# A change to a kernel

A Trainium2 kernel in Tile. Each change is traced through the code before it is run; then its result is given, and at the end why.

## The inputs

From the reference program:

~~~python
D_MODEL = 1024
BATCH = 1
SEQ = 1024
DEPTH = 1
N_MEM = 256
MIX_WIDTH = D_MODEL
POOL_WIDTH = MIX_WIDTH // 2
POOL_GROUPS = 4
POOL_GROUP_DIM = POOL_WIDTH // POOL_GROUPS
POOL_WINDOWS = (2, 4, 8, 16)
GLA_VALUE_WIDTH = MIX_WIDTH - POOL_WIDTH
GLA_KEY_WIDTH = GLA_VALUE_WIDTH // 2
GLA_HEADS = 4
GLA_DK = GLA_KEY_WIDTH // GLA_HEADS
GLA_DV = GLA_VALUE_WIDTH // GLA_HEADS
GLA_GATE_RANK = 16
GLA_GATE_NORMALIZER = 16.0
GLA_CHUNK = 64
OFF_Q = POOL_WIDTH
OFF_K = OFF_Q + GLA_KEY_WIDTH
OFF_V = OFF_K + GLA_KEY_WIDTH
OFF_G = OFF_V + GLA_VALUE_WIDTH
OFF_R = OFF_G + GLA_GATE_RANK
IN_PROJ_WIDTH = OFF_R + GLA_VALUE_WIDTH
XATTN_HEADS = 4
XATTN_HEAD_DIM = D_MODEL // XATTN_HEADS
D_FF = 2816
CONV_WIDTH = 3
EPS = 1e-6
kernel_name = 'hybrid_pool_gla_memxattn_convffn'
_drawn_inputs = setup_inputs
def setup_inputs(seed: int = 0) -> dict:
    key = jax.random.key(seed)
    ks = jax.random.split(key, 24)
    f32 = jnp.float32
    L = DEPTH
    def nrm(k, shape, scale):
        return jax.random.normal(k, shape, f32) * scale
    def gain(k, shape):
        return 1.0 + 0.05 * jax.random.normal(k, shape, f32)
    return {
        'x': jax.random.normal(ks[0], (BATCH, SEQ, D_MODEL), f32),
        'mem': jax.random.normal(ks[1], (BATCH, N_MEM, D_MODEL), f32),
        'norm_mix_w': gain(ks[2], (L, D_MODEL)),
        'w_in': nrm(ks[3], (L, D_MODEL, IN_PROJ_WIDTH), D_MODEL ** -0.5),
        'pool_w': nrm(ks[4], (L, POOL_GROUPS, POOL_GROUP_DIM, POOL_GROUP_DIM), POOL_GROUP_DIM ** -0.5),
        'pool_scale': 0.5 + 0.05 * jax.random.normal(ks[5], (L, POOL_WIDTH), f32),
        'gk_w2': nrm(ks[6], (L, GLA_GATE_RANK, GLA_KEY_WIDTH), GLA_GATE_RANK ** -0.5),
        'gk_b': nrm(ks[7], (L, GLA_KEY_WIDTH), 0.1),
        'gla_norm_w': gain(ks[8], (L, GLA_DV)),
        'w_out': nrm(ks[9], (L, MIX_WIDTH, D_MODEL), MIX_WIDTH ** -0.5),
        'norm_xattn_w': gain(ks[10], (L, D_MODEL)),
        'norm_mem_w': gain(ks[11], (L, D_MODEL)),
        'xattn_wq': nrm(ks[12], (L, D_MODEL, D_MODEL), D_MODEL ** -0.5),
        'xattn_wkv': nrm(ks[13], (L, D_MODEL, 2 * D_MODEL), D_MODEL ** -0.5),
        'xattn_wo': nrm(ks[14], (L, D_MODEL, D_MODEL), D_MODEL ** -0.5),
        'norm_ffn_w': gain(ks[15], (L, D_MODEL)),
        'ffn_w_up': nrm(ks[16], (L, D_MODEL, 2 * D_FF), D_MODEL ** -0.5),
        'ffn_conv_w': nrm(ks[17], (L, CONV_WIDTH, 2 * D_FF), CONV_WIDTH ** -0.5),
        'ffn_conv_b': nrm(ks[18], (L, 2 * D_FF), 0.01),
        'ffn_w_down': nrm(ks[19], (L, D_FF, D_MODEL), D_FF ** -0.5),
        'norm_final_w': gain(ks[20], (D_MODEL,)),
    }
def setup_inputs(seed=0):
    import zlib
    import numpy as np
    out = dict(_drawn_inputs(seed))
    spreads = {}
    factors = {'gk_b': 3.033,
     'norm_xattn_w': 8.0,
     'norm_mem_w': 7.453,
     'ffn_conv_b': 48.639,
     'norm_ffn_w': 8.0}
    for name, (base, spread) in spreads.items():
        noise = np.random.default_rng([zlib.crc32(name.encode()), seed]).standard_normal(out[name].shape)
        drawn = base * np.exp(spread * noise) if base else spread * noise
        out[name] = __import__('jax').numpy.asarray(drawn.astype(out[name].dtype))
    for name, factor in factors.items():
        out[name] = (out[name] * factor).astype(out[name].dtype)
    return out
~~~

## The kernel

This version passes the check below. Parts that the changes do not touch are left out, as marked.

~~~python
from contextlib import ExitStack
import concourse.bass as bass
import concourse.tile as tile
from concourse import mybir
from concourse.masks import make_identity
from concourse._compat import with_exitstack
F32 = mybir.dt.float32
F32R = mybir.dt.float32r
AF = mybir.ActivationFunctionType
ALU = mybir.AluOpType
AX = mybir.AxisListType
PSUM = bass.MemoryType.PSUM
P = 128
T = 1024
D = 1024
KT = D // P
TB = 512
NB = T // TB
M = 256
DFF = 2816
NF = DFF // P
EPS = 1e-6
WINDOWS = (2, 4, 8, 16)
HALO = 16
OFF_Q, OFF_K, OFF_V, OFF_R = 512, 768, 1024, 1552
class Pair:
    def __init__(self, hi, lo):
        self.hi, self.lo = hi, lo
    def __getitem__(self, idx):
        return Pair(self.hi[idx], self.lo[idx])
@with_exitstack
def hybrid_layer(ctx: ExitStack, tc: tile.TileContext, x, mem, norm_mix_w, w_in, pool_w, pool_scale,
                 gk_w2, gk_b, gla_norm_w, w_out, norm_xattn_w, norm_mem_w, wq, wkv, wo,
                 norm_ffn_w, w_up, conv_w, conv_b, w_down, norm_final_w, out):
    nc = tc.nc
    const = ctx.enter_context(tc.tile_pool(name="const", bufs=1))
    big = ctx.enter_context(tc.tile_pool(name="big", bufs=40))
    wts = ctx.enter_context(tc.tile_pool(name="wts", bufs=4))
    tmp = ctx.enter_context(tc.tile_pool(name="tmp", bufs=6))
    small = ctx.enter_context(tc.tile_pool(name="small", bufs=8))
    first = ExitStack()
    mixc = first.enter_context(tc.tile_pool(name="mixc", bufs=1))
    psA = first.enter_context(tc.tile_pool(name="psA", bufs=5, space=PSUM))
    psB = first.enter_context(tc.tile_pool(name="psB", bufs=3, space=PSUM))
    uid = [0]
    psum_open = [True]
    def nm(s):
        uid[0] += 1
        return f"{s}{uid[0]}"
    def f4(*shape):
        return big.tile([P, *shape], F32, tag="big", name=nm("f"))
    def r4(*shape):
        return big.tile([P, *shape], F32R, tag="big", name=nm("r"))
    def t2(n=528):
        return tmp.tile([P, n], F32, tag="tmp", name=nm("t"))
    def sc(n):
        return small.tile([P, n], F32, tag="small", name=nm("s"))
    def bankA():
        return psA.tile([P, 512], F32, tag="psA", name=nm("pa"))
    def bankB():
        if not psum_open:
            return bankU()
        return psB.tile([P, 512], F32, tag="psB", name=nm("pb"))
    def mm3(ps, l, r, start, stop):
        nc.tensor.matmul(ps, l.hi, r.hi, start=start, stop=False)
        nc.tensor.matmul(ps, l.hi, r.lo, start=False, stop=False)
        nc.tensor.matmul(ps, l.lo, r.hi, start=False, stop=stop)
    def split(dst, src, scale=None):
        if scale is None:
            nc.scalar.activation(dst.hi, src, AF.Copy)
            nc.vector.tensor_tensor(dst.lo, src, dst.hi.bitcast(F32), ALU.subtract)
        else:
            nc.scalar.activation(dst.hi, src, AF.Copy, scale=scale)
            nc.vector.scalar_tensor_tensor(dst.lo, src, scale, dst.hi.bitcast(F32), ALU.mult, ALU.subtract)
    def cols(src, c0):
        return chunk((src[:, c0:c0 + P].rearrange("(k p) c -> p k c", p=P), KT, P))
    def rows(src, k0, nk, c0, n):
        return chunk((src[k0 * P:(k0 + nk) * P, c0:c0 + n].rearrange("(k p) c -> p k c", p=P), nk, n))
    def wunit(src, a, b):
        w = Pair(wts.tile([P, a, b], F32R, tag="whi", name=nm("wh")),
                 wts.tile([P, a, b], F32R, tag="wlo", name=nm("wl")))
        ia = nc.scalar.activation(w.hi, src, AF.Copy)
        ib = nc.vector.tensor_tensor(w.lo, src, w.hi.bitcast(F32), ALU.subtract)
        if starting:
            tc.keep_in_program_order(ia)
            tc.keep_in_program_order(ib)
        return w
    def chunk(spec):
        src, a, b, roomy = *spec, early[0]
        raw = []
        def issue():
            if not raw:
                raw.append(f4(a, b) if roomy else wts.tile([P, a, b], F32, tag="wraw", bufs=2, name=nm("wr")))
                dma(raw[0], src)
        if roomy:
            issues.append(issue)
        def unit(half):
            issue()
            return wunit(raw[0][:, half * (a // 2):(half + 1) * (a // 2), :], a // 2, b)
        return [lambda: unit(0), lambda: unit(1)]
    early, issues = [False], []
    class Stream:
        AHEAD = 2
        def __init__(self):
            self.make, self.units, self.pos = [], [], 0
        def load(self, upto):
            while len(self.units) < min(upto, len(self.make)):
                self.units.append(self.make[len(self.units)]())
        def take(self, ahead=AHEAD):
            self.load(self.pos + 1 + ahead)
            w, self.units[self.pos] = self.units[self.pos], None
            self.pos += 1
            return w
    ws = Stream()
    starting = [True]
    class Job:
        def __init__(self, specs, gen):
            self.specs, self.gen, self.done, self.open, self.limit = specs, gen, False, False, None
    plan = []
    def job(specs, gen):
        j = Job(specs, gen)
        for c in specs:
            ws.make.extend(c)
        plan.append(j)
        return j
    def step():
        if not plan or not plan[0].open:
            return None
        j = plan[0]
        if j.limit is not None:
            if j.limit == 0:
                return None
            j.limit -= 1
        if not hasattr(j.gen, "__next__"):
            j.gen = j.gen()
        for cost in j.gen:
            return cost
        j.done = True
        plan.pop(0)
        return 0.0
    def fill(us):
        while us > 0:
            c = step()
            if c is None:
                return
            us -= c
    def finish(j):
        while not j.done:
            plan[0].open, plan[0].limit = True, None
            step()
    def weave(chain):
        for us in chain:
            fill(us)
    def proj_feat(ps, h, n=TB):
        for k in range(KT):
            if k % 4 == 0:
                w = ws.take()
            mm3(ps, w[:, k % 4, :], h.k(k), k == 0, k == KT - 1)
            yield n * 3 / 2400
    def proj_tok(banks, feat, nk, step_k, n):
        for kc in range(0, nk, step_k // 2):
            w = ws.take()
            for i, ps in enumerate(banks):
                for kk in range(step_k // 2):
                    a = feat.k(kc + kk)
                    mm3(ps, a[:, i * P:(i + 1) * P], w[:, kk, :], kc + kk == 0, kc + kk == nk - 1)
                    yield n * 3 / 2400
    class Feat:
        def __init__(self, n, nk=KT):
            self.per = 1024 // n
            self.hi = [r4(self.per, n) for _ in range(nk // self.per)]
            self.lo = [r4(self.per, n) for _ in range(nk // self.per)]
        def k(self, k):
            return Pair(self.hi[k // self.per][:, k % self.per, :], self.lo[k // self.per][:, k % self.per, :])
        def put(self, k0, nk, c0, n, src, scale=None):
            for j in range(0, nk, self.per):
                m = min(self.per, nk)
                t, o = (k0 + j) // self.per, (k0 + j) % self.per
                split(Pair(self.hi[t][:, o:o + m, c0:c0 + n], self.lo[t][:, o:o + m, c0:c0 + n]),
                      src[:, j:j + m, :], scale)
    class Parts:
        def __init__(self):
            self.parts = []
        def k(self, k):
            return self.parts[k // 2].k(k % 2)
    ident = const.tile([P, P], F32, name="ident")
    make_identity(nc, ident)
    halfneg = const.tile([P, 4], F32, name="halfneg")
    nc.gpsimd.memset(halfneg, -0.5)
    def dma(dst, src):
        ins = nc.sync.dma_start(out=dst, in_=src)
        if starting:
            tc.keep_in_program_order(ins)
    def bcast_row(src, q=nc.gpsimd):
        w = f4(D)
        ins = q.dma_start(out=w, in_=src.partition_broadcast(P))
        if starting:
            tc.keep_in_program_order(ins)
        return w
    def load_x(t):
        xt = f4(D)
        dma(xt, x[t * P:(t + 1) * P, :])
        return xt
    def normed(xt, wb):
        y = f4(D)
        ss = sc(1)
        nc.scalar.activation(y, xt, AF.Square, accum_out=ss)
        nc.gpsimd.tensor_scalar(ss, ss, 1.0 / D, EPS, ALU.mult, ALU.add)
        rs = sc(1)
        nc.gpsimd.tensor_tensor(rs, ss, halfneg[:, 0:1], ALU.pow)
        nc.vector.scalar_tensor_tensor(y, xt, rs, wb, ALU.mult, ALU.mult)
        return y
    def put_T(xn, feat, c0):
        for q in range(2):
            ps = bankB()
            for j in range(4):
                nc.tensor.transpose(ps[:, j * P:(j + 1) * P], xn[:, (4 * q + j) * P:(4 * q + j + 1) * P], ident)
            feat.put(4 * q, 4, c0, P, ps.rearrange("p (k c) -> p k c", k=4))
    def norm_feat(tiles, wb, feat, lead=5.0):
        ahead = normed(tiles[0](), wb)
        yield lead
        for i in range(len(tiles)):
            xn = ahead
            if i + 1 < len(tiles):
                ahead = normed(tiles[i + 1](), wb)
            put_T(xn, feat, i * P)
            yield 4.0
    hmix = [None, None]
    vv, gl, kf, qf, rr, mixs = ([None, None] for _ in range(6))
    def vg_job(b):
        def gen():
            v = vv[b] = [f4(2, 512), f4(2, 512)]
            g = gl[b] = t2(64).rearrange("p (t c) -> p t c", t=4)
            for half in range(2):
                banks = [bankA() for _ in range(4)]
                yield from proj_tok([ps[:, 0:264] for ps in banks], hmix[b], KT, 4, 264)
                for i, ps in enumerate(banks):
                    vt = v[i // 2][:, i % 2, :]
                    if half == 0:
                        nc.scalar.activation(vt[:, 0:264], ps[:, 0:264], AF.Copy)
                    else:
                        nc.vector.tensor_copy(g[:, i, :], ps[:, 248:264])
                        nc.scalar.activation(vt[:, 264:512], ps[:, 0:248], AF.Copy)
        return job([rows(w_in, kc, 4, OFF_V + half * 264, 264) for half in range(2) for kc in (0, 4)], gen)
    def feat_job(src, c0, nf, h, evac, n=TB):
        def gen():
            for f in range(nf):
                ps = bankA()
                yield from proj_feat(ps[:, 0:n], h(), n)
                evac(f, ps[:, 0:n])
        return job([cols(src, c0 + f * P) for f in range(nf)], gen)
    def kq_job(b, off, dst):
        def evac(f, ps):
            if f == 0:
                dst[b] = f4(2, TB)
            nc.scalar.activation(dst[b][:, f, :], ps, AF.Copy)
        return feat_job(w_in, off, 2, lambda: hmix[b], evac)
    def r_job(b):
        def evac(f, ps):
            if f == 0:
                rr[b] = [f4(2, TB), f4(2, TB)]
            nc.scalar.activation(rr[b][f // 2][:, f % 2, :], ps, AF.Copy)
        return feat_job(w_in, OFF_R, 4, lambda: hmix[b], evac)
    def pool_mm(b, g, pooled):
        ps = bankB()
        nc.tensor.matmul(ps, poolw[:, g, :], pooled[:, 0:TB], start=True, stop=True)
        split(mixs[b].k(g), ps, pscale(g))
    def pool_job(b):
        def gen():
            pend = None
            for g, w in enumerate(WINDOWS):
                ps = bankA()
                yield from proj_feat(ps, hmix[b])
                pt = t2()
                nc.vector.tensor_copy(pt[:, 0:HALO], phalo[:, g, :])
                nc.scalar.activation(pt[:, HALO:], ps, AF.Copy)
                if b + 1 < NB:
                    nc.vector.tensor_copy(phalo[:, g, :], pt[:, TB:])
                s, o = pt, 0
                for j in range(g + 1):
                    d = 1 << j
                    o += d
                    s2 = t2()
                    nc.vector.tensor_tensor(s2[:, o:], s[:, o:], s[:, o - d:TB + HALO - d], ALU.add)
                    s = s2
                pooled = s2 = t2()
                nc.vector.scalar_tensor_tensor(pooled[:, 0:TB], s[:, HALO:], 1.0 / w, pt[:, HALO:], ALU.mult,
                                               ALU.subtract)
                if b == 0:
                    nc.vector.tensor_tensor(pooled[:, 0:w], s[:, HALO:HALO + w], invcnt[:, 0:w], ALU.mult)
                    nc.vector.tensor_tensor(pooled[:, 0:w], pooled[:, 0:w], pt[:, HALO:HALO + w], ALU.subtract)
                if pend:
                    pool_mm(*pend)
                    yield 0.9
                pend = (b, g, pooled)
            yield from spare(5.0)
            pool_mm(*pend)
        return job([cols(w_in, g * P) for g in range(4)], gen)
    def spare(us):
        return
        yield
    xres = [None] * 8
    def tok_job(src, feat, b, c0, n, reload=False, by_tile=False):
        sk = 1024 // n
        def gen():
            if by_tile:
                us = [ws.take(0) for _ in range(KT // (sk // 2))]
                for i in range(4):
                    ps = bankA()
                    for k in range(KT):
                        mm3(ps[:, 0:n], feat().k(k)[:, i * P:(i + 1) * P], us[k // (sk // 2)][:, k % (sk // 2), :],
                            k == 0, k == KT - 1)
                        yield n * 3 / 2400
                    xr = xres[4 * b + i][:, c0:c0 + n]
                    nc.vector.tensor_tensor(xr, ps[:, 0:n], xr, ALU.add)
                return
            banks = [bankA() for _ in range(4)]
            yield from proj_tok([ps[:, 0:n] for ps in banks], feat(), KT, sk, n)
            if reload:
                for i in range(4):
                    xres[4 * b + i] = load_x(4 * b + i)
            for i in range(4):
                xr = xres[4 * b + i][:, c0:c0 + n]
                nc.vector.tensor_tensor(xr, banks[i][:, 0:n], xr, ALU.add)
        return job([rows(src, kc, sk, c0, n) for kc in range(0, KT, sk)], gen)
    mem_t = Pair(None, None)
    att = {}
    def kmem_evac(f, ps):
        if f == 0:
            att["K"] = Feat(M)
        att["K"].put(f, 1, 0, M, ps.unsqueeze(1))
    def vmem_gen():
        V = att["V"] = [Pair(r4(D), r4(D)) for _ in range(2)]
        for half in range(2):
            banks = [bankA() for _ in range(2)]
            yield from proj_tok(banks, att["m"], KT, 2, 512)
            for i in range(2):
                split(V[i][:, half * 512:(half + 1) * 512], banks[i])
    hx, oo = [None, None], [None, None]
    def q_job(b, hd):
        def evac(f, ps):
            if f == 0:
                att["q", b, hd] = Feat(TB, 2)
            att["q", b, hd].put(f, 1, 0, TB, ps.unsqueeze(1), 0.0625)
        return feat_job(wq, hd * 256, 2, lambda: hx[b], evac)
    J = {}
    early[0] = True
    J["km"] = feat_job(wkv, 0, 8, lambda: att["m"], kmem_evac, M)
    J["vm"] = job([rows(wkv, kc, 2, D + half * 512, 512) for half in range(2) for kc in range(0, KT, 2)], vmem_gen)
    early[0] = False
    for b in range(NB):
        J["vg", b] = vg_job(b)
# ... lines 353 to 355 left out
        J["p", b] = pool_job(b)
        for c0 in (0, 512):
            J["wout", b, c0] = tok_job(w_out, lambda b=b: mixs[b], b, c0, 512, c0 == 0)
    for hd in range(4):
        J["xq", 0, hd] = q_job(0, hd)
    for hd in range(4):
        J["xq", 1, hd] = q_job(1, hd)
        J["wo", 0, hd] = tok_job(wo, lambda: oo[0], 0, hd * 256, 256)
    J["wo", 1, 0] = tok_job(wo, lambda: oo[1], 1, 0, 512)
    J["wo", 1, 512] = tok_job(wo, lambda: oo[1], 1, 512, 256)
    J["wo", 1, 768] = tok_job(wo, lambda: oo[1], 1, 768, 256, by_tile=True)
    def allow(*keys):
        for k in keys:
            J[k].open = True
    def load_m(i):
        mt = f4(D)
        dma(mt, mem[i * P:(i + 1) * P, :])
        return mt
    mts = [load_m(0)]
    wb_mem = bcast_row(norm_mem_w, nc.sync)
    mts.append(load_m(1))
    att["m"] = Feat(M)
    xn = [normed(mts[i], wb_mem) for i in range(2)]
    ws.load(4)
    xts = [load_x(0)]
    wb_mix = bcast_row(norm_mix_w, nc.sync)
    for i in range(1, 4):
        issues[i + 1]()
        xts.append(load_x(i))
    put_T(xn[0], att["m"], 0)
    put_T(xn[1], att["m"], P)
    hmix[0] = Feat(TB)
    tm = mixc.tile([P, 130], F32, name="tm")
# ... lines 389 to 397 left out
    invcnt = mixc.tile([P, 16], F32, name="invcnt")
    for t in range(16):
        nc.gpsimd.memset(invcnt[:, t:t + 1], 1.0 / (t + 1))
    glT = mixc.tile([17, TB], F32, name="glT")
    nc.gpsimd.memset(glT, 1.0)
    qbd = mixc.tile([P, 2, 2, P], F32, name="qbd")
    nc.gpsimd.memset(qbd, 0.0)
    state = mixc.tile([P, 2, P], F32, name="state")
    phalo = mixc.tile([P, 4, HALO], F32, name="phalo")
# ... lines 407 to 414 left out
    gkw = mixc.tile([17, 256], F32, name="gkw")
    nc.sync.dma_start(out=gkw[0:16, :], in_=gk_w2)
    nc.sync.dma_start(out=gkw[16:17, :], in_=gk_b.rearrange("(o c) -> o c", o=1))
    poolw = mixc.tile([P, 4, P], F32, name="poolw")
    nc.sync.dma_start(out=poolw, in_=pool_w.rearrange("g c d -> c g d"))
    vec = const.tile([P, 181], F32, name="vec")
    def make_vec():
        ps = bankB()
        nc.tensor.transpose(ps[:, 0:88], rows_a[0:88, :], ident[0:88, 0:88])
        nc.tensor.transpose(ps[:, 88:181], rows_b[0:93, :], ident[0:93, 0:93])
        nc.vector.tensor_copy(vec, ps[:, 0:181])
    def cw(j, f):
        return vec[:, j * 44 + f:j * 44 + f + 1]
    def cb(f):
        return vec[:, 132 + f:133 + f]
    def pscale(g):
        return vec[:, 176 + g:177 + g]
    gnw = vec[:, 180:181]
    def gla(b):
        lg = f4(4, 256)
        ps = bankB()
# ... lines 436 to 448 left out
        for ps, a in zs:
            nc.scalar.activation(a, a, AF.Exp, scale=-1.0)
        for ps, a in zs:
            nc.scalar.activation(a, a, AF.Ln, bias=1.0)
        for j, (ps, a) in enumerate(zs):
# ... lines 454 to 458 left out
        for c in range(4):
# ... lines 460 to 529 left out
            nc.vector.tensor_tensor(on3, po3, rs.unsqueeze(2).broadcast_to([P, 4, P]), ALU.mult)
            def close(on3=on3, c=c, cs=cs):
                finish(J["r", b])
                if c == 0:
                    for t in rr[b]:
                        nc.scalar.activation(t, t, AF.Silu)
                ps = bankB()
                for h in range(4):
                    nc.tensor.transpose(ps[:, h * P:(h + 1) * P], on3[:, h, :], ident)
                ps3 = ps.rearrange("p (h e) -> p h e", h=4)
                m = t2(512).rearrange("p (h e) -> p h e", h=4)
                for j in range(2):
                    nc.vector.scalar_tensor_tensor(m[:, 2 * j:2 * j + 2, :], ps3[:, 2 * j:2 * j + 2, :], gnw,
                                                   rr[b][j][:, :, cs], ALU.mult, ALU.mult)
                mixs[b].put(4, 4, c * P, P, m)
# ... lines 545 to 550 left out
    weave(norm_feat([lambda i=i: xts[i] for i in range(4)], wb_mix, hmix[0], 5.0))
# ... lines 552 to 556 left out
    J["wout", 0, 0].open, J["wout", 0, 0].limit = True, 16
    weave(gla(0))
    finish(J["p", 0])
    J["wout", 0, 0].limit = None
    allow(("wout", 0, 0), ("wout", 0, 512))
    hmix[1] = Feat(TB)
    weave(norm_feat([lambda i=i: load_x(4 + i) for i in range(4)], wb_mix, hmix[1]))
    finish(J["q", 1])
    mixs[1] = Feat(TB)
    allow(("r", 1), ("p", 1))
    wb_x = bcast_row(norm_xattn_w)
    J["wout", 1, 0].open, J["wout", 1, 0].limit = True, 16
    weave(gla(1))
    finish(J["p", 1])
    J["wout", 1, 0].limit = None
    allow(("wout", 1, 0), ("wout", 1, 512))
    hx[0] = Feat(TB)
    weave(norm_feat([lambda i=i: xres[i] for i in range(4)], wb_x, hx[0]))
    def attend(b, hd):
        q, K, V = att["q", b, hd], att["K"], att["V"]
        if hd == 0:
            oo[b] = Parts()
        pT = Feat(TB, 2)
        prs = []
        for i in range(2):
            ps = bankB()
            for t in range(2):
                ts_ = slice((2 * i + t) * P, (2 * i + t + 1) * P)
                for kk in range(2):
                    mm3(ps[:, t * M:(t + 1) * M], q.k(kk)[:, ts_], K.k(2 * hd + kk), kk == 0, kk == 1)
            ps3 = ps.rearrange("p (t m) -> p t m", t=2)
            mx = sc(2)
            nc.vector.tensor_reduce(mx, ps3, AX.X, ALU.max, negate=True)
            pr = t2(512)
            sm = sc(2)
            for t in range(2):
                nc.scalar.activation(pr[:, t * M:(t + 1) * M], ps3[:, t, :], AF.Exp,
                                     bias=mx[:, t:t + 1], accum_out=sm[:, t:t + 1])
            rc = sc(2)
            nc.vector.reciprocal(rc, sm)
            for t in range(2):
                nc.vector.tensor_scalar(pr[:, t * M:(t + 1) * M], pr[:, t * M:(t + 1) * M],
                                        rc[:, t:t + 1], None, ALU.mult)
            prs.append(pr)
            yield 1.5 + i
        for i in range(2):
            ps = bankB()
            for mc in range(2):
                for t in range(2):
                    nc.tensor.transpose(ps[:, (2 * mc + t) * P:(2 * mc + t + 1) * P],
                                        prs[i][:, t * M + mc * P:t * M + (mc + 1) * P], ident)
            pT.put(0, 2, 2 * i * P, 2 * P, ps.rearrange("p (j t) -> p j t", j=2))
            yield 1.5 + i
        o = Feat(TB, 2)
        oo[b].parts.append(o)
        for e in range(2):
            f = 2 * hd + e
            ps = bankA()
            for mc in range(2):
                mm3(ps, V[mc][:, f * P:(f + 1) * P], pT.k(mc), mc == 0, mc == 1)
            o.put(e, 1, 0, TB, ps.unsqueeze(1))
    finish(J["wout", 1, 512])
    allow(("xq", 0, 0))
    hx[1] = Feat(TB)
    weave(norm_feat([lambda i=i: xres[4 + i] for i in range(4)], wb_x, hx[1]))
    finish(J["xq", 0, 0])
    for hd in range(4):
        nxt = ("xq", 0, hd + 1) if hd < 3 else ("xq", 1, 0)
        allow(nxt)
        weave(attend(0, hd))
        finish(J[nxt])
    for hd in range(4):
        finish(J["xq", 1, hd])
        allow(("wo", 0, hd))
        weave(attend(1, hd))
    finish(J["wo", 0, 3])
    allow(("wo", 1, 0), ("wo", 1, 512), ("wo", 1, 768))
    wb_f = bcast_row(norm_ffn_w)
    H3 = [Feat(TB)]
    weave(norm_feat([lambda i=i: xres[i] for i in range(4)], wb_f, H3[0]))
    finish(J["wo", 1, 768])
    first.close()
    psU = ctx.enter_context(tc.tile_pool(name="psU", bufs=8, space=PSUM))
    psum_open.clear()
    bankU = lambda: psU.tile([P, 512], F32, tag="psU", name=nm("pu"))
    wsum = ctx.enter_context(tc.tile_pool(name="wsum", bufs=2))
    def s2():
        return wsum.tile([P, 512], F32, tag="wsum", name=nm("ws"))
    def asf(r):
        return r.bitcast(F32)
    FP = 2
    NPLAIN = 2
    HK = KT // 2
    gs = {}
    raws = [1]
    def conv(ps, f, halo, keep):
        if keep:
            h = sc(2)
            nc.vector.tensor_copy(h, ps[:, TB - 2:TB])
        c = t2(512)
        nc.scalar.activation(c, ps, AF.Identity, bias=cb(f), scale=cw(2, f))
        nc.vector.scalar_tensor_tensor(c[:, 1:], ps[:, 0:TB - 1], cw(1, f), c[:, 1:], ALU.mult, ALU.add)
        nc.vector.scalar_tensor_tensor(c[:, 2:], ps[:, 0:TB - 2], cw(0, f), c[:, 2:], ALU.mult, ALU.add)
        if halo is not None:
            nc.vector.scalar_tensor_tensor(c[:, 0:1], halo[:, 1:2], cw(1, f), c[:, 0:1], ALU.mult, ALU.add)
            nc.vector.scalar_tensor_tensor(c[:, 0:2], halo, cw(0, f), c[:, 0:2], ALU.mult, ALU.add)
        return (c, h) if keep else (c, None)
    def swiglu(f, b, cg, cv):
        nc.scalar.activation(cg, cg, AF.Silu)
        nc.vector.tensor_tensor(cg, cg, cv, ALU.mult)
        g = r4(2, TB)
        gs[f, b] = Pair(g[:, 0, :], g[:, 1, :])
        split(gs[f, b], cg)
    def up_plain(f):
        def gen():
            u, halo, c = {}, {}, {}
            order = [(i, b) for i in range(2) for b in range(NB)]
            if f == 0:
                order = [(i, b) for b in range(NB) for i in range(2)]
            for i, b in order:
                if b == 0:
                    u[i] = [ws.take(0), ws.take(0 if f == 0 else ws.AHEAD)]
                ps = bankU()
                for k in range(KT):
                    mm3(ps, u[i][k // HK][:, k % HK, :], H3[b].k(k), k == 0, k == KT - 1)
                    yield 0.65
                c[i, b], halo[i] = conv(ps, i * NF + f, halo.get(i), b == 0)
                if (1 - i, b) in c:
                    swiglu(f, b, c[0, b], c[1, b])
        return job([cols(w_up, (off + f) * P) for off in (0, NF)], gen)
    def strassen_units(f):
        st = {}
        def raw(i):
            raws[0] += 1
            pool, tag, bufs = (wsum, "wraw3", 1) if raws[0] % 3 == 0 else (wts, "wraw", 2)
            t = pool.tile([P, KT, P], F32, tag=tag, bufs=bufs, name=nm("wr"))
            c0 = (i * NF + f) * P
            dma(t, w_up[:, c0:c0 + P].rearrange("(k p) c -> p k c", p=P))
            return t[:, 0:HK, :], t[:, HK:KT, :]
        def v4():
            return s2().rearrange("p (k c) -> p k c", k=HK)
        def a11():
            st[11], st[12] = raw(0)
            return wunit(st[11], HK, P)
        def n2():
            st[21], st[22] = raw(1)
            st[1], st[2] = v4(), v4()
            nc.gpsimd.tensor_tensor(st[1], st[21], st[22], ALU.add)
            nc.gpsimd.tensor_tensor(st[2], st[1], st[11], ALU.subtract)
            return wunit(st[2], HK, P)
        def n3():
            st[3] = v4()
            nc.gpsimd.tensor_tensor(st[3], st[11], st[21], ALU.subtract)
            return wunit(st[3], HK, P)
        def n4():
            nc.gpsimd.tensor_tensor(st[2], st[12], st[2], ALU.subtract)
            return wunit(st[2], HK, P)
        return [a11, n2, lambda: wunit(st[12], HK, P), lambda: wunit(st[1], HK, P), n3, n4,
                lambda: wunit(st[22], HK, P)]
    def up_strassen(f, between=None):
        fg, fv = f, NF + f
        def gen():
            def product(B):
                w, ps = ws.take(), bankU()
                for k in range(HK):
                    mm3(ps, w[:, k, :], B(k), k == 0, k == HK - 1)
                    yield 0.65
                return ps
            def add(dst, ps, other):
                nc.vector.tensor_tensor(dst, ps, other, ALU.add)
            ps = yield from product(lambda k: H3[0].k(k))
            g0, u, w, v1 = t2(512), t2(512), None, None
            nc.scalar.activation(g0, ps, AF.Copy)
            ps = yield from product(lambda k: TT[2].k(k))
            add(u, ps, g0)
            ps = yield from product(lambda k: H3[0].k(HK + k))
            add(g0, ps, g0)
            cg0, hg = conv(g0, fg, None, True)
            if between:
                yield from between[1]()
            ps = yield from product(lambda k: TT[1].k(k))
            g1 = t2(512)
            add(g1, ps, u)
            ps = yield from product(lambda k: H3[1].k(k))
            v1 = t2(512)
            add(v1, ps, g1)
            add(u, ps, u)
            ps = yield from product(lambda k: H3[1].k(HK + k))
            add(g1, ps, g1)
            cg1, _ = conv(g1, fg, hg, False)
            ps = yield from product(lambda k: TT[4].k(k))
            add(u, ps, u)
            cv0, hv = conv(u, fv, None, True)
            swiglu(f, 0, cg0, cv0)
            cv1, _ = conv(v1, fv, hv, False)
            swiglu(f, 1, cg1, cv1)
        units = strassen_units(f)
        if between:
            return job([units[:3], *between[0], units[3:]], gen)
        return job([units], gen)
    def down_mm(ps, part, t, u):
        for i in range(FP):
            g = gs[part * FP + i, t // 4]
            mm3(ps, g[:, (t % 4) * P:(t % 4 + 1) * P], u[i][:, 0, :], i == 0, i == FP - 1)
            yield 0.65
    def down_norm(part):
# ... lines 763 to 778 left out
        nc.gpsimd.tensor_tensor(rs, ss, halfneg[:, 0:1], ALU.pow)
        for half, q in enumerate((nc.sync, nc.scalar)):
            hs = slice(half * 512, (half + 1) * 512)
            nc.vector.scalar_tensor_tensor(y7[:, hs], xres[7][:, hs], rs, wb[:, hs], ALU.mult, ALU.mult)
            q.dma_start(out=out[7 * P:, hs], in_=y7[:, hs])
    def down(part):
        last = part == NF // FP - 1
        def gen():
            if last:
                yield from down_norm(part)
                return
            for half in range(2):
                u = [ws.take(0), ws.take()]
                for t in range(8):
                    ps = bankU()
                    yield from down_mm(ps, part, t, u)
                    xr = xres[t][:, half * 512:(half + 1) * 512]
                    nc.vector.tensor_tensor(xr, ps, xr, ALU.add)
        return [rows(w_down, part * FP, FP, half * 512, 512) for half in range(2)], gen
    plain = [up_plain(f) for f in range(NPLAIN)]
    up_strassen(2, down(0))
    up_strassen(3)
    for part in range(1, NF // FP):
        if 2 * part + 2 < NF:
            up_strassen(2 * part + 2)
        job(*down(part))
        if 2 * part + 3 < NF:
            up_strassen(2 * part + 3)
    TT = {i: None for i in (1, 2, 4)}
    def whole(feat, k):
        h = feat.k(k)
        r = t2(512)
        nc.gpsimd.tensor_tensor(r, asf(h.hi), asf(h.lo), ALU.add)
        return r
    def put1(feat, k, src):
        feat.put(k, 1, 0, TB, src.unsqueeze(1))
    def sums():
        for i in TT:
            TT[i] = Feat(TB, HK)
        for k in range(HK):
            b11, b12 = whole(H3[0], k), whole(H3[1], k)
            nc.vector.tensor_tensor(b11, b12, b11, ALU.subtract)
            put1(TT[1], k, b11)
            b22 = whole(H3[1], HK + k)
            nc.vector.tensor_tensor(b22, b22, b11, ALU.subtract)
            put1(TT[2], k, b22)
            b21 = whole(H3[0], HK + k)
            nc.vector.tensor_tensor(b21, b21, b22, ALU.subtract)
            put1(TT[4], k, b21)
            yield 5.0
    def sums3():
        for k in range(HK):
            b12, b22 = whole(H3[1], k), whole(H3[1], HK + k)
            nc.vector.tensor_tensor(b22, b22, b12, ALU.subtract)
            put1(H3[1], k, b22)
    ws.load(ws.pos + 2)
    H3.append(Feat(TB))
    plain[0].open = True
    n3 = norm_feat([lambda i=i: xres[4 + i] for i in range(4)], wb_f, H3[1])
    for us in n3:
        fill(min(us, 2.0))
    plain[1].open = True
    weave(sums())
    finish(plain[1])
    sums3()
    for j in list(plan):
        finish(j)
_INS = ["x", "mem", "norm_mix_w", "w_in", "pool_w", "pool_scale", "gk_w2", "gk_b", "gla_norm_w", "w_out",
        "norm_xattn_w", "norm_mem_w", "xattn_wq", "xattn_wkv", "xattn_wo", "norm_ffn_w", "ffn_w_up",
        "ffn_conv_w", "ffn_conv_b", "ffn_w_down", "norm_final_w"]
def kernel(**inputs):
    import numpy as _np
    import concourse.bacc as _bacc
    from concourse.bass_utils import run_bass_kernel_spmd as _run
    nc = _bacc.Bacc("TRN2", target_bir_lowering=False, num_devices=1)
    arrays, args = {}, []
    for name in _INS:
# ... lines 856 to 859 left out
        args.append(nc.dram_tensor(f"in_{name}_dram", a.shape, mybir.dt.from_np(a.dtype), kind="ExternalInput").ap())
    args.append(nc.dram_tensor("out_0_dram", (T, D), F32, kind="ExternalOutput").ap())
    with tile.TileContext(nc) as tc:
        hybrid_layer(tc, *args)
    r = _run(nc, [arrays], core_ids=[0])
    return r.results[0]["out_0_dram"].reshape(1, T, D)
~~~

## The check

Each version is built for the chip and then run in the instruction-level simulator with its race detector on. The run must end, and the outputs must be finite and agree with the reference within bounds. A version can fail by a data race, a semaphore race, a deadlock, NaN or inf, wrong values, a read of memory that it has not written, or a refusal by the build. The simulator fills memory that was never written with NaN and refuses most reads of bytes that still belong to an earlier tile. Tile gives a tile its slot at its first write; tiles of one tag take their slots in the order in which the code first writes them, while other ready work may be reordered; a deadlock over slots is found when the kernel is built.

## Change 1, to the kernel above

~~~diff
--- before.py
+++ after.py
@@ -22,6 +22,7 @@
 EPS = 1e-6
 WINDOWS = (2, 4, 8, 16)
 HALO = 16
+HK = KT // 2
 OFF_Q, OFF_K, OFF_V, OFF_R = 512, 768, 1024, 1552
 class Pair:
     def __init__(self, hi, lo):
@@ -40,10 +41,10 @@
     small = ctx.enter_context(tc.tile_pool(name="small", bufs=8))
     first = ExitStack()
     mixc = first.enter_context(tc.tile_pool(name="mixc", bufs=1))
-    psA = first.enter_context(tc.tile_pool(name="psA", bufs=5, space=PSUM))
-    psB = first.enter_context(tc.tile_pool(name="psB", bufs=3, space=PSUM))
+    psA = ctx.enter_context(tc.tile_pool(name="psA", bufs=5, space=PSUM))
+    psB = ctx.enter_context(tc.tile_pool(name="psB", bufs=3, space=PSUM))
     uid = [0]
-    psum_open = [True]
+    turn = [0]
     def nm(s):
         uid[0] += 1
         return f"{s}{uid[0]}"
@@ -58,9 +59,10 @@
     def bankA():
         return psA.tile([P, 512], F32, tag="psA", name=nm("pa"))
     def bankB():
-        if not psum_open:
-            return bankU()
         return psB.tile([P, 512], F32, tag="psB", name=nm("pb"))
+    def bankU():
+        turn[0] += 1
+        return (bankA if turn[0] % 8 in (0, 1, 5, 6, 7) else bankB)()
     def mm3(ps, l, r, start, stop):
         nc.tensor.matmul(ps, l.hi, r.hi, start=start, stop=False)
         nc.tensor.matmul(ps, l.hi, r.lo, start=False, stop=False)
@@ -74,18 +76,22 @@
             nc.vector.scalar_tensor_tensor(dst.lo, src, scale, dst.hi.bitcast(F32), ALU.mult, ALU.subtract)
     def cols(src, c0):
         return chunk((src[:, c0:c0 + P].rearrange("(k p) c -> p k c", p=P), KT, P))
-    def rows(src, k0, nk, c0, n):
-        return chunk((src[k0 * P:(k0 + nk) * P, c0:c0 + n].rearrange("(k p) c -> p k c", p=P), nk, n))
-    def wunit(src, a, b):
-        w = Pair(wts.tile([P, a, b], F32R, tag="whi", name=nm("wh")),
-                 wts.tile([P, a, b], F32R, tag="wlo", name=nm("wl")))
+    def rows(src, k0, nk, c0, n, roomy=False):
+        return chunk((src[k0 * P:(k0 + nk) * P, c0:c0 + n].rearrange("(k p) c -> p k c", p=P), nk, n), roomy)
+    def wunit(src, a, b, roomy=False):
+        if roomy:
+            t = r4(2, a, b)
+            w = Pair(t[:, 0], t[:, 1])
+        else:
+            w = Pair(wts.tile([P, a, b], F32R, tag="whi", name=nm("wh")),
+                     wts.tile([P, a, b], F32R, tag="wlo", name=nm("wl")))
         ia = nc.scalar.activation(w.hi, src, AF.Copy)
         ib = nc.vector.tensor_tensor(w.lo, src, w.hi.bitcast(F32), ALU.subtract)
         if starting:
             tc.keep_in_program_order(ia)
             tc.keep_in_program_order(ib)
         return w
-    def chunk(spec):
+    def chunk(spec, lasting=False):
         src, a, b, roomy = *spec, early[0]
         raw = []
         def issue():
@@ -96,7 +102,7 @@
             issues.append(issue)
         def unit(half):
             issue()
-            return wunit(raw[0][:, half * (a // 2):(half + 1) * (a // 2), :], a // 2, b)
+            return wunit(raw[0][:, half * (a // 2):(half + 1) * (a // 2), :], a // 2, b, lasting)
         return [lambda: unit(0), lambda: unit(1)]
     early, issues = [False], []
     class Stream:
@@ -172,6 +178,8 @@
             self.lo = [r4(self.per, n) for _ in range(nk // self.per)]
         def k(self, k):
             return Pair(self.hi[k // self.per][:, k % self.per, :], self.lo[k // self.per][:, k % self.per, :])
+        def slot(self, k):
+            return Pair(self.hi[k // self.per], self.lo[k // self.per])
         def put(self, k0, nk, c0, n, src, scale=None):
             for j in range(0, nk, self.per):
                 m = min(self.per, nk)
@@ -179,10 +187,14 @@
                 split(Pair(self.hi[t][:, o:o + m, c0:c0 + n], self.lo[t][:, o:o + m, c0:c0 + n]),
                       src[:, j:j + m, :], scale)
     class Parts:
-        def __init__(self):
-            self.parts = []
+        def __init__(self, n, *parts):
+            self.n, self.parts = n, list(parts)
         def k(self, k):
-            return self.parts[k // 2].k(k % 2)
+            return self.parts[k // self.n].k(k % self.n)
+        def slot(self, k):
+            return self.parts[k // self.n].slot(k % self.n)
+        def put(self, k0, nk, *a):
+            self.parts[k0 // self.n].put(k0 % self.n, nk, *a)
     ident = const.tile([P, P], F32, name="ident")
     make_identity(nc, ident)
     halfneg = const.tile([P, 4], F32, name="halfneg")
@@ -211,11 +223,14 @@
         nc.vector.scalar_tensor_tensor(y, xt, rs, wb, ALU.mult, ALU.mult)
         return y
     def put_T(xn, feat, c0):
+        pss = []
         for q in range(2):
             ps = bankB()
             for j in range(4):
                 nc.tensor.transpose(ps[:, j * P:(j + 1) * P], xn[:, (4 * q + j) * P:(4 * q + j + 1) * P], ident)
-            feat.put(4 * q, 4, c0, P, ps.rearrange("p (k c) -> p k c", k=4))
+            pss.append(ps.rearrange("p (k c) -> p k c", k=4))
+            feat.put(4 * q, 4, c0, P, pss[q])
+        return pss
     def norm_feat(tiles, wb, feat, lead=5.0):
         ahead = normed(tiles[0](), wb)
         yield lead
@@ -300,20 +315,25 @@
         return
         yield
     xres = [None] * 8
-    def tok_job(src, feat, b, c0, n, reload=False, by_tile=False):
+    tiles = [0]
+    def tile_job(src, feat, b, c0):
+        def gen():
+            us = [ws.take(0) for _ in range(8)]
+            tiles[0] = 0
+            for i in range(4):
+                for h in range(2):
+                    ps = bankA()
+                    for k in range(KT):
+                        mm3(ps[:, 0:256], feat().k(k)[:, i * P:(i + 1) * P], us[4 * h + k // 2][:, k % 2, :],
+                            k == 0, k == KT - 1)
+                        yield 0.32
+                    xr = xres[4 * b + i][:, c0 + h * 256:c0 + (h + 1) * 256]
+                    nc.vector.tensor_tensor(xr, ps[:, 0:256], xr, ALU.add)
+                tiles[0] = i + 1
+        return job([rows(src, kc, 4, c0 + h * 256, 256, h == 1) for h in range(2) for kc in (0, 4)], gen)
+    def tok_job(src, feat, b, c0, n, reload=False):
         sk = 1024 // n
         def gen():
-            if by_tile:
-                us = [ws.take(0) for _ in range(KT // (sk // 2))]
-                for i in range(4):
-                    ps = bankA()
-                    for k in range(KT):
-                        mm3(ps[:, 0:n], feat().k(k)[:, i * P:(i + 1) * P], us[k // (sk // 2)][:, k % (sk // 2), :],
-                            k == 0, k == KT - 1)
-                        yield n * 3 / 2400
-                    xr = xres[4 * b + i][:, c0:c0 + n]
-                    nc.vector.tensor_tensor(xr, ps[:, 0:n], xr, ALU.add)
-                return
             banks = [bankA() for _ in range(4)]
             yield from proj_tok([ps[:, 0:n] for ps in banks], feat(), KT, sk, n)
             if reload:
@@ -323,7 +343,6 @@
                 xr = xres[4 * b + i][:, c0:c0 + n]
                 nc.vector.tensor_tensor(xr, banks[i][:, 0:n], xr, ALU.add)
         return job([rows(src, kc, sk, c0, n) for kc in range(0, KT, sk)], gen)
-    mem_t = Pair(None, None)
     att = {}
     def kmem_evac(f, ps):
         if f == 0:
@@ -362,8 +381,7 @@
         J["xq", 1, hd] = q_job(1, hd)
         J["wo", 0, hd] = tok_job(wo, lambda: oo[0], 0, hd * 256, 256)
     J["wo", 1, 0] = tok_job(wo, lambda: oo[1], 1, 0, 512)
-    J["wo", 1, 512] = tok_job(wo, lambda: oo[1], 1, 512, 256)
-    J["wo", 1, 768] = tok_job(wo, lambda: oo[1], 1, 768, 256, by_tile=True)
+    J["wo", 1, 512] = tile_job(wo, lambda: oo[1], 1, 512)
     def allow(*keys):
         for k in keys:
             J[k].open = True
@@ -575,7 +593,7 @@
     def attend(b, hd):
         q, K, V = att["q", b, hd], att["K"], att["V"]
         if hd == 0:
-            oo[b] = Parts()
+            oo[b] = Parts(2)
         pT = Feat(TB, 2)
         prs = []
         for i in range(2):
@@ -630,25 +648,56 @@
         allow(("wo", 0, hd))
         weave(attend(1, hd))
     finish(J["wo", 0, 3])
-    allow(("wo", 1, 0), ("wo", 1, 512), ("wo", 1, 768))
+    allow(("wo", 1, 0), ("wo", 1, 512))
     wb_f = bcast_row(norm_ffn_w)
     H3 = [Feat(TB)]
     weave(norm_feat([lambda i=i: xres[i] for i in range(4)], wb_f, H3[0]))
-    finish(J["wo", 1, 768])
+    finish(J["wo", 1, 0])
+    H3.append(Parts(HK, Feat(TB, HK), Feat(TB, HK)))
+    TT = {}
+    def whole(feat, k0, c0):
+        r = t2(512).rearrange("p (k c) -> p k c", k=HK)
+        for j in (0, 2):
+            h = feat.slot(k0 + j)[:, :, c0:c0 + P]
+            tc.keep_in_program_order(
+                nc.gpsimd.tensor_tensor(r[:, j:j + 2, :], h.hi.bitcast(F32), h.lo.bitcast(F32), ALU.add))
+        return r
+    def less(dst, a, b):
+        nc.vector.tensor_tensor(dst, a, b, ALU.subtract)
+    def sums(i, b12=None, b22=None, b11=None, b21=None):
+        c0 = i * P
+        b11 = b11 or whole(H3[0], 0, c0)
+        less(b11, b12 or whole(H3[1], 0, c0), b11)
+        TT[1].put(0, HK, c0, P, b11)
+        t = whole(H3[1], HK, c0) if b22 is None else t2(512).rearrange("p (k c) -> p k c", k=HK)
+        less(t, t if b22 is None else b22, b11)
+        TT[2].put(0, HK, c0, P, t)
+        b21 = b21 or whole(H3[0], HK, c0)
+        less(b21, b21, t)
+        TT[4].put(0, HK, c0, P, b21)
+    def sums3(i):
+        c0 = i * P
+        b12, b22 = whole(H3[1], 0, c0), whole(H3[1], HK, c0)
+        less(b22, b22, b12)
+        TT[3].put(0, HK, c0, P, b22)
+    plan[0].open = True
+    b1 = [[whole(H3[0], k0, i * P) for k0 in (0, HK)] for i in range(2)]
+    for i in range(4):
+        while tiles[0] <= i:
+            step()
+        if i:
+            put_T(xn, H3[1], (i - 1) * P)
+        xn = normed(xres[4 + i], wb_f)
+    finish(J["wo", 1, 512])
     first.close()
-    psU = ctx.enter_context(tc.tile_pool(name="psU", bufs=8, space=PSUM))
-    psum_open.clear()
-    bankU = lambda: psU.tile([P, 512], F32, tag="psU", name=nm("pu"))
     wsum = ctx.enter_context(tc.tile_pool(name="wsum", bufs=2))
     def s2():
         return wsum.tile([P, 512], F32, tag="wsum", name=nm("ws"))
-    def asf(r):
-        return r.bitcast(F32)
+    late = []
+    NPLAIN = 1
     FP = 2
-    NPLAIN = 2
-    HK = KT // 2
     gs = {}
-    raws = [1]
+    raws = [0]
     def conv(ps, f, halo, keep):
         if keep:
             h = sc(2)
@@ -676,13 +725,15 @@
             for i, b in order:
                 if b == 0:
                     u[i] = [ws.take(0), ws.take(0 if f == 0 else ws.AHEAD)]
-                ps = bankU()
+                ps = bankA()
                 for k in range(KT):
                     mm3(ps, u[i][k // HK][:, k % HK, :], H3[b].k(k), k == 0, k == KT - 1)
                     yield 0.65
-                c[i, b], halo[i] = conv(ps, i * NF + f, halo.get(i), b == 0)
-                if (1 - i, b) in c:
-                    swiglu(f, b, c[0, b], c[1, b])
+                def close(i=i, b=b, ps=ps):
+                    c[i, b], halo[i] = conv(ps, i * NF + f, halo.get(i), b == 0)
+                    if (1 - i, b) in c:
+                        swiglu(f, b, c[0, b], c[1, b])
+                late.append(close)
         return job([cols(w_up, (off + f) * P) for off in (0, NF)], gen)
     def strassen_units(f):
         st = {}
@@ -737,7 +788,7 @@
             ps = yield from product(lambda k: TT[1].k(k))
             g1 = t2(512)
             add(g1, ps, u)
-            ps = yield from product(lambda k: H3[1].k(k))
+            ps = yield from product(lambda k: TT[3].k(k))
             v1 = t2(512)
             add(v1, ps, g1)
             add(u, ps, u)
@@ -796,6 +847,8 @@
                     nc.vector.tensor_tensor(xr, ps, xr, ALU.add)
         return [rows(w_down, part * FP, FP, half * 512, 512) for half in range(2)], gen
     plain = [up_plain(f) for f in range(NPLAIN)]
+    for f in range(NPLAIN, 2):
+        up_strassen(f)
     up_strassen(2, down(0))
     up_strassen(3)
     for part in range(1, NF // FP):
@@ -804,43 +857,23 @@
         job(*down(part))
         if 2 * part + 3 < NF:
             up_strassen(2 * part + 3)
-    TT = {i: None for i in (1, 2, 4)}
-    def whole(feat, k):
-        h = feat.k(k)
-        r = t2(512)
-        nc.gpsimd.tensor_tensor(r, asf(h.hi), asf(h.lo), ALU.add)
-        return r
-    def put1(feat, k, src):
-        feat.put(k, 1, 0, TB, src.unsqueeze(1))
-    def sums():
-        for i in TT:
-            TT[i] = Feat(TB, HK)
-        for k in range(HK):
-            b11, b12 = whole(H3[0], k), whole(H3[1], k)
-            nc.vector.tensor_tensor(b11, b12, b11, ALU.subtract)
-            put1(TT[1], k, b11)
-            b22 = whole(H3[1], HK + k)
-            nc.vector.tensor_tensor(b22, b22, b11, ALU.subtract)
-            put1(TT[2], k, b22)
-            b21 = whole(H3[0], HK + k)
-            nc.vector.tensor_tensor(b21, b21, b22, ALU.subtract)
-            put1(TT[4], k, b21)
-            yield 5.0
-    def sums3():
-        for k in range(HK):
-            b12, b22 = whole(H3[1], k), whole(H3[1], HK + k)
-            nc.vector.tensor_tensor(b22, b22, b12, ALU.subtract)
-            put1(H3[1], k, b22)
-    ws.load(ws.pos + 2)
-    H3.append(Feat(TB))
+    ws.load(ws.pos + 4)
     plain[0].open = True
-    n3 = norm_feat([lambda i=i: xres[4 + i] for i in range(4)], wb_f, H3[1])
-    for us in n3:
-        fill(min(us, 2.0))
-    plain[1].open = True
-    weave(sums())
-    finish(plain[1])
-    sums3()
+    fill(6.0)
+    for i in (1, 2, 4):
+        TT[i] = Feat(TB, HK)
+    b2 = put_T(xn, H3[1], 3 * P)
+    for i in range(3):
+        sums(i, None, None, *(b1[i] if i < len(b1) else ()))
+    sums(3, *b2)
+    for j in plain:
+        finish(j)
+    ws.load(ws.pos + 4)
+    TT[3] = Feat(TB, HK)
+    for i in range(4):
+        sums3(i)
+    for f in late:
+        f()
     for j in list(plan):
         finish(j)
 _INS = ["x", "mem", "norm_mix_w", "w_in", "pool_w", "pool_scale", "gk_w2", "gk_b", "gla_norm_w", "w_out",
~~~

### Trace

1. Hunks in order.
- `HK` becomes a module constant (4).
- `psA`/`psB` (5 + 3 banks) move from `first` to `ctx`; `turn` and a new `bankU` replace `psum_open` and `psU`.
- `rows`, `wunit`, `chunk` gain a flag that puts a weight unit in tag `big` through `r4(2, a, b)`.
- `Feat.slot` is new; `Parts` takes `n` and gains `slot` and `put`.
- `put_T` returns its two PSUM views.
- `tile_job` replaces the two `wo` jobs at columns 512 and 768; `tok_job` loses `by_tile`.
- `H3[1]` becomes `Parts(HK, Feat, Feat)`; `whole`, `sums`, `sums3` work per token tile on [P,4,128]; `TT[3]` is new.
- `NPLAIN` 2→1, `raws` 1→0, `up_plain` uses `bankA` and defers its evacuation to `late`; `up_strassen(1)` is added.
- The start of the FFN is rewritten.

2. PSUM budget. Do the banks fit without `psU`? 5 + 3 = 8 two-KiB banks, the eight that the Trainium skill's PSUM page gives. `bankU` for turns 1..8 yields A,B,B,B,A,A,A,A: five A and three B. This equals the old count of eight.

3. Pool nesting. `psA` and `psB` are opened after `mixc`, yet `first.close()` ends `mixc` while they stay open. `mixc` is SBUF and they are PSUM. `mixc` is still the last SBUF pool open, and `wsum` opens only after it closes. A builder check on nesting across spaces is not shown; within each space the order is nested.

4. Roomy units. `rows(wo, kc, 4, .., 256, True)` makes halves [P,2,256]; `r4(2,2,256)` is 1024 words, 4 KiB, exactly a `big` slot. `t[:, 0]` and `t[:, 1]` are written by the same ACT and DVE lines as before. In `tile_job`, h=0 uses `us[0..3]` and h=1 `us[4..7]`: k=0 reads `us[4*h]` row 0, k=5 reads `us[4*h+2]` row 1, k=7 reads `us[4*h+3]` row 1, matching chunks kc=0 and kc=4. Does holding eight units overrun `whi`? Only the four h=0 units sit there, with four slots; `take(0)` loads no further ahead. The raw loads pass through two `wraw` slots, each freed by its two splits.

5. Control loop. Can `plan[0].open = True` meet an empty plan, or `while tiles[0] <= i: step()` spin? The weave gives 5.0 plus four times 4.0; wo(1,0) costs 32×0.64 = 20.48. Rounded up per fill that is 8 steps, then 7, 7, 7, then 3 left, so `tile_job` merely begins (about seven steps of 0.32 out of 64). It remains `plan[0]`, open and unlimited. `tiles[0]` is reset at its start, and becomes i+1 only after both halves of xres[4+i] are added, so `normed(xres[4 + i])` is traced after its writers. At i=3 the generator sets 4 and returns. The loop ends.

6. `big` slots (40) in the tile phase: xres 8, H3[0] 8, oo[1] 8, wb_f 1, roomy units 4, H3[1] 8 (two Feats of 4), two normed tiles: 39. Older Feats, K and V have had their last readers traced. It fits.

7. `big` in the FFN start. After the last `normed` and `put_T`, wb_f, xn, oo[1] and the units are free: 8 + 8 + 8 + TT[1,2,4] 12 = 36. TT[3] is first written in `sums3(0)` while H3[1].parts[0] is still read by `sums3(1..3)`: 36 + 4 = 40. Does a `gs` tile compete? No: `late` runs after `sums3`, so `gs` writes follow TT[3] in tag order. parts[0] is read last by `sums3(3)` and the plain matmuls already traced; it then frees four slots. Steady state is 36, the old figure (there T3 overwrote H3[1]), so later `gs` use has the same four slots.

8. `tmp` slots (6). `b1` holds four tiles. `sums(0)`: `b12` takes the fifth, and `less` ends it; `t` takes at most the sixth. `b11`, `b21` and `t` end with the trip. Could another `t2` fall between? `normed` uses `f4` and `sc`; `fill(6.0)` runs `up_plain`, whose `conv` is deferred. `sums(2)`: three to four tiles. `late` peaks at four or fewer. No slot cycle.

9. Held PSUM. `up_plain(0)` holds four `bankA` until `late`; five exist. `b2` holds two `psB` until `sums(3)`, and nothing between needs `psB`. The `late` order (0,0),(1,0),(0,1),(1,1) binds `i, b, ps` by default arguments; `halo` is set at b=0 and read at b=1, and `swiglu` fires at the second and fourth.

10. Data. `put_T` writes H3[1] tiles 0..2 at i=1..3 and tile 3 before `sums`; the (·,1) plain matmuls come after: `fill(6.0)` is ten steps of 0.65, eight of (0,0) and two of (1,0), both on H3[0]. `Parts.put(4*q, 4, ..)` goes to parts[q] at offset 0; `slot(HK+2)` is parts[1].hi[1], whose rows are k=6,7. Each `whole` fills [P,4,128] in two calls, so every byte is written.

11. Algebra: `less(b11, b12, b11)` is b12−b11 (T1), `t` = b22−T1 (T2), `b21`−`t` (T4), and `sums3` is b22−b12 (T3). `up_strassen` now reads `TT[3]` where H3[1] held that value, and `H3[1].k(HK + k)` remains b22. Using the transposed PSUM value for tile 3 instead of hi+lo differs only by rounding.

12. Engine legality. `less(b11, b2[0], b11)` and `less(t, b2[1], b11)` run on VectorE with one PSUM input; the Trainium skill's PSUM page allows at most one. GpSimd in `whole` touches only SBUF. `b11 or whole(..)` tests an access pattern's truth; 128 partitions would be nonzero if length decides.

13. `raws`. Calls 1, 2 (f=1) go to `wraw`; for f=2, call 3 is `wraw3` and call 4 `wraw`. This matters because `down(0)`'s raws sit between f=2's units: one `wraw` slot stays free for them. Both at `wraw` would have blocked; starting from 0 avoids it. `ws.load(ws.pos + 4)` loads four units into four `whi` slots, released by the plain matmuls already traced.

14. Left-out lines (`down_norm`, parts of `gla`) could use a removed name such as `asf`; the printed lines show no such use. The riskiest new access is TT[3] taking the last four of 40 `big` slots, closed by `late` placing `gs` after `sums3`. With no fault met, the forecast is a pass; residual risk lies in the pool nesting of step 3 and in that exact slot count.

Verdict before the run: it passes the check (chance of passing: 83 in 100).

### Result

The version passed the check.

## Why change 1 passed

A near version deadlocked:

~~~text
DeadlockException: Deadlock detected!
Tile wr1262_6587 (needed by I-6588, InstDMACopy from kernel.py::195) is waiting for a slot of tag 'wraw' of pool 'wts' (bufs=2); all of that tag's slots are held by wr1241_6495, wr1246_6521.
Tile ws1286_6709 (needed by I-6710, InstTensorTensor from kernel.py::713) is waiting for a slot of tag 'wsum' of pool 'wsum' (bufs=2); all of that tag's slots are held by ws1247_6523, ws1248_6524.
Tile wr1348_7021 (needed by I-7022, InstDMACopy from kernel.py::195) is waiting for a slot of tag 'wraw3' of pool 'wsum' (bufs=1); all of that tag's slots are held by wr1305_6819.
[cut]
~~~

From that version to this one (the hunks that bear on the fault; 12 others are left out):

~~~diff
--- before.py
+++ after.py
@@ -639,19 +653,50 @@
     H3 = [Feat(TB)]
     weave(norm_feat([lambda i=i: xres[i] for i in range(4)], wb_f, H3[0]))
+    finish(J["wo", 1, 0])
+    H3.append(Parts(HK, Feat(TB, HK), Feat(TB, HK)))
+    TT = {}
+    def whole(feat, k0, c0):
+        r = t2(512).rearrange("p (k c) -> p k c", k=HK)
+        for j in (0, 2):
+            h = feat.slot(k0 + j)[:, :, c0:c0 + P]
+            tc.keep_in_program_order(
+                nc.gpsimd.tensor_tensor(r[:, j:j + 2, :], h.hi.bitcast(F32), h.lo.bitcast(F32), ALU.add))
+        return r
+    def less(dst, a, b):
+        nc.vector.tensor_tensor(dst, a, b, ALU.subtract)
+    def sums(i, b12=None, b22=None, b11=None, b21=None):
+        c0 = i * P
+        b11 = b11 or whole(H3[0], 0, c0)
+        less(b11, b12 or whole(H3[1], 0, c0), b11)
+        TT[1].put(0, HK, c0, P, b11)
+        t = whole(H3[1], HK, c0) if b22 is None else t2(512).rearrange("p (k c) -> p k c", k=HK)
+        less(t, t if b22 is None else b22, b11)
+        TT[2].put(0, HK, c0, P, t)
+        b21 = b21 or whole(H3[0], HK, c0)
+        less(b21, b21, t)
+        TT[4].put(0, HK, c0, P, b21)
+    def sums3(i):
+        c0 = i * P
+        b12, b22 = whole(H3[1], 0, c0), whole(H3[1], HK, c0)
+        less(b22, b22, b12)
+        TT[3].put(0, HK, c0, P, b22)
+    plan[0].open = True
+    b1 = [[whole(H3[0], k0, i * P) for k0 in (0, HK)] for i in range(2)]
+    for i in range(4):
+        while tiles[0] <= i:
+            step()
+        if i:
+            put_T(xn, H3[1], (i - 1) * P)
+        xn = normed(xres[4 + i], wb_f)
     finish(J["wo", 1, 512])
     first.close()
-    psU = ctx.enter_context(tc.tile_pool(name="psU", bufs=8, space=PSUM))
-    psum_open.clear()
-    bankU = lambda: psU.tile([P, 512], F32, tag="psU", name=nm("pu"))
     wsum = ctx.enter_context(tc.tile_pool(name="wsum", bufs=2))
     def s2():
         return wsum.tile([P, 512], F32, tag="wsum", name=nm("ws"))
-    def asf(r):
-        return r.bitcast(F32)
+    late = []
+    NPLAIN = 1
     FP = 2
-    NPLAIN = 1
-    HK = KT // 2
     gs = {}
-    raws = [1]
+    raws = [0]
     def conv(ps, f, halo, keep):
         if keep:
~~~

The tightest place is `up_strassen(2, down(0))`, whose units are `[units[:3], *between[0], units[3:]]`: the weight loads of `down(0)` come while both raw tiles of feature 2 are still needed by `n3`, `n4` and the last unit. Tag `wraw` has two slots. `raws[0] % 3 == 0` sends every third raw tile to `wraw3`.

With `raws = [0]`, feature 1 makes calls 1 and 2 (`wraw`), feature 2 calls 3 (`wraw3`) and 4 (`wraw`), so one `wraw` slot serves `down(0)`. The near version kept `raws = [1]` with `NPLAIN = 1`: feature 1 made calls 2 and 3, feature 2 calls 4 and 5, both `wraw`.

The message fits: `wraw` is held by wr1241 and wr1246, and ws1247, ws1248 are numbered just after wr1246, as `n2` names `st[1]` and `st[2]` after `raw(1)`. The waiting wr1262 is then likely `down(0)`'s first load. Its holders are released by later units, whose `whi` tiles come after `down(0)`'s in tag order, so the wait closes a cycle. The `wraw3` wait is likely a consequence.

The rule, from the stated Tile behaviour and the message: tiles of a tag get slots in code order. The kernel before the change kept `raws = [1]` safely because `NPLAIN = 2` made feature 2 the first caller, with calls 2 (`wraw`) and 3 (`wraw3`).

On a chip. No chip run of this version is shown, and a pass in the simulator leaves that open.

The trace in hindsight. The forecast was right. Step 13 decided it: it counted calls 1 to 4 correctly and saw that two feature-2 tiles at `wraw` would block, which the near run shows. Step 14 nevertheless ranked the `big` slots and pool nesting as the main risks and left this one out.

The recounted figures hold: 39, 36 and 40 `big` slots, 20.48 with 8, 7, 7, 7 and 3 steps, ten steps in `fill(6.0)`, five A and three B banks.

Step 3 (nesting across spaces) and step 12 (truth of an access pattern) rested on a guess; the pass settles the nesting for this builder, and of the truth test it shows only that it does no harm, since a false answer would merely have `whole` compute the same values again. Step 14 set aside left-out lines, and the run met no missing name.

To carry over. When a change alters which jobs run first, recount any counter that chooses a pool tag by remainder, and list which slots are still held where another job's loads are placed between a job's units.
